# Final normalisation tail shared among vector, scalar and GpSimd engines, and the first expert's gather moved to other PSUM banks

A Trainium2 kernel in raw Bass, reviewed for correctness before it was run.

## The reference

~~~python
import math
import jax, jax.numpy as jnp
from jax import lax
import numpy as np
D_MODEL = 1024
BATCH = 1
SEQ = 256
DEPTH = 2
D_RNN = D_MODEL
N_LRU_BLOCKS = 8
LRU_BLOCK = D_RNN // N_LRU_BLOCKS
CONV_WIDTH = 4
CONV_PAD_LEFT = 1
LRU_C = 8.0
HEAD_DIM = 64
HEADS_PER_GROUP = 4
WINDOWS = (128, 512, 2048)
DILATIONS = (1, 4, 16)
N_GROUPS = len(WINDOWS)
N_ATT_HEADS = N_GROUPS * HEADS_PER_GROUP
ATT_WIDTH = N_ATT_HEADS * HEAD_DIM
ATT_OUT = HEADS_PER_GROUP * HEAD_DIM
ROT_DIM = HEAD_DIM // 4
ROPE_THETA = 500000.0
BAND_BLOCK = 64
N_BRANCHES = 2
IN_WIDTH = 2 * D_RNN + 3 * ATT_WIDTH + N_BRANCHES * D_MODEL
D_FF = 2816
N_EXPERTS = 8
TOP_K = 2
D_EXPERT = 3584
N_DENSE = (DEPTH + 1) // 2
N_MOE = DEPTH // 2
RMS_EPS = 1e-6
kernel_name = "hybrid_rglru_dilated_attn_moe_encoder"
def rms_norm(x, g):
    xf = x.astype(jnp.float32)
    y = xf * lax.rsqrt(jnp.mean(xf * xf, axis=-1, keepdims=True) + RMS_EPS)
    return (y * g.astype(jnp.float32)).astype(x.dtype)
def rotary_tables(seq_len):
    pos = jnp.arange(seq_len, dtype=jnp.float32)
    inv_freq = ROPE_THETA ** (-jnp.arange(0, ROT_DIM, 2, dtype=jnp.float32) / ROT_DIM)
    ang = pos[:, None] * inv_freq[None, :]
    return jnp.cos(ang), jnp.sin(ang)
def partial_rotary(t, cos, sin):
    half = ROT_DIM // 2
    rot = t[..., :ROT_DIM].astype(jnp.float32)
    t1, t2 = rot[..., :half], rot[..., half:]
    c, s = cos[None, :, None, :], sin[None, :, None, :]
    rotated = jnp.concatenate([t1 * c - t2 * s, t2 * c + t1 * s], axis=-1).astype(t.dtype)
    return jnp.concatenate([rotated, t[..., ROT_DIM:]], axis=-1)
def centred_depthwise_conv(x, w, b):
    S = x.shape[1]
    xp = jnp.pad(x, ((0, 0), (CONV_PAD_LEFT, CONV_WIDTH - 1 - CONV_PAD_LEFT), (0, 0)))
    y = b
    for j in range(CONV_WIDTH):
        y = y + xp[:, j:j + S] * w[j]
    return y
def _linear_scan_combine(left, right):
    a_l, b_l = left
    a_r, b_r = right
    return a_l * a_r, a_r * b_l + b_r
def rg_lru_direction(xc, w_r, b_r, w_i, b_i, lam, reverse):
    B, S, _ = xc.shape
    xb = xc.reshape(B, S, N_LRU_BLOCKS, LRU_BLOCK)
    r = jax.nn.sigmoid(jnp.einsum('bsnc,ncd->bsnd', xb, w_r.astype(jnp.float32)).reshape(B, S, D_RNN) + b_r)
    i = jax.nn.sigmoid(jnp.einsum('bsnc,ncd->bsnd', xb, w_i.astype(jnp.float32)).reshape(B, S, D_RNN) + b_i)
    log_a = -LRU_C * r * jax.nn.softplus(-lam.astype(jnp.float32))
    a = jnp.exp(log_a)
    u = jnp.sqrt(-jnp.expm1(2.0 * log_a)) * (i * xc)
    if reverse:
        a, u = jnp.flip(a, axis=1), jnp.flip(u, axis=1)
    _, h = lax.associative_scan(_linear_scan_combine, (a, u), axis=1)
    if reverse:
        h = jnp.flip(h, axis=1)
    return h
def dilated_band_attention(q, k, v, dilation, half_keys):
    B, S, H, Dh = q.shape
    L = S // dilation
    def by_residue(t):
        return t.reshape(B, L, dilation, H, Dh).transpose(0, 2, 1, 3, 4)
    qs, ks, vs = by_residue(q), by_residue(k), by_residue(v)
    C = math.gcd(L, BAND_BLOCK)
    nb = L // C
    W = C + 2 * half_keys
    pad = ((0, 0), (0, 0), (half_keys, half_keys), (0, 0), (0, 0))
    kp, vp = jnp.pad(ks, pad), jnp.pad(vs, pad)
    idx = (jnp.arange(nb) * C)[:, None] + jnp.arange(W)[None, :]
    kb = kp[:, :, idx].astype(jnp.float32)
    vb = vp[:, :, idx].astype(jnp.float32)
    qb = qs.reshape(B, dilation, nb, C, H, Dh).astype(jnp.float32)
    s = jnp.einsum('brnqhd,brnkhd->brnhqk', qb, kb) * (HEAD_DIM ** -0.5)
    rel = jnp.arange(W)[None, :] - half_keys - jnp.arange(C)[:, None]
    band = jnp.abs(rel) <= half_keys
    kpos = idx - half_keys
    in_range = (kpos >= 0) & (kpos < L)
    mask = band[None, :, :] & in_range[:, None, :]
    s = jnp.where(mask[None, None, :, None, :, :], s, -jnp.inf)
    lse = jax.nn.logsumexp(s, axis=-1)
    p = jnp.exp(s - lse[..., None])
    o = jnp.einsum('brnhqk,brnkhd->brnqhd', p, vb)
    o = o.reshape(B, dilation, L, H, Dh).transpose(0, 2, 1, 3, 4).reshape(B, S, H, Dh)
    lse = lse.transpose(0, 1, 2, 4, 3).reshape(B, dilation, L, H).transpose(0, 2, 1, 3).reshape(B, S, H)
    return o, lse
def hybrid_mixer(h, w_in, conv_w, conv_b, w_rgate, b_rgate, w_igate, b_igate, lru_lambda,
                 w_proj_lru, w_proj_att, w_out, cos, sin):
    B, S, _ = h.shape
    z = h @ w_in
    cuts = [int(c) for c in np.cumsum([D_RNN, D_RNN, ATT_WIDTH, ATT_WIDTH, ATT_WIDTH])]
    x_rnn, y_gate, q, k, v, g = jnp.split(z, cuts, axis=-1)
    xc = centred_depthwise_conv(x_rnn, conv_w, conv_b).astype(jnp.float32)
    h_fwd = rg_lru_direction(xc, w_rgate[0], b_rgate[0], w_igate[0], b_igate[0], lru_lambda[0], False)
    h_bwd = rg_lru_direction(xc, w_rgate[1], b_rgate[1], w_igate[1], b_igate[1], lru_lambda[1], True)
    lru = ((h_fwd + h_bwd) * jax.nn.gelu(y_gate.astype(jnp.float32), approximate=True)).astype(h.dtype)
    branch_lru = lru @ w_proj_lru
    q = partial_rotary(q.reshape(B, S, N_ATT_HEADS, HEAD_DIM), cos, sin)
    k = partial_rotary(k.reshape(B, S, N_ATT_HEADS, HEAD_DIM), cos, sin)
    v = v.reshape(B, S, N_ATT_HEADS, HEAD_DIM)
    outs, lses = [], []
    for grp in range(N_GROUPS):
        sl = slice(grp * HEADS_PER_GROUP, (grp + 1) * HEADS_PER_GROUP)
        o, lse = dilated_band_attention(q[:, :, sl], k[:, :, sl], v[:, :, sl],
                                        DILATIONS[grp], WINDOWS[grp] // (2 * DILATIONS[grp]))
        outs.append(o)
        lses.append(lse)
    mix = jax.nn.softmax(jnp.stack(lses, axis=0), axis=0)
    att = jnp.sum(mix[..., None] * jnp.stack(outs, axis=0), axis=0)
    branch_att = att.reshape(B, S, ATT_OUT).astype(h.dtype) @ w_proj_att
    gates = jax.nn.sigmoid(g.astype(jnp.float32)).reshape(B, S, N_BRANCHES, D_MODEL)
    merged = gates[:, :, 0] * branch_lru.astype(jnp.float32) + gates[:, :, 1] * branch_att.astype(jnp.float32)
    return merged.astype(h.dtype) @ w_out
def swiglu(h, w_gate, w_up, w_down):
    return (jax.nn.silu(h @ w_gate) * (h @ w_up)) @ w_down
def moe_swiglu(h, w_router, w_gate, w_up, w_down):
    logits = (h @ w_router).astype(jnp.float32)
    top_val, top_idx = lax.top_k(logits, TOP_K)
    top_w = jax.nn.softmax(top_val, axis=-1)
    combine = jnp.sum(jax.nn.one_hot(top_idx, N_EXPERTS, dtype=jnp.float32) * top_w[..., None], axis=-2)
    out = jnp.zeros(h.shape, jnp.float32)
    for e in range(N_EXPERTS):
        y = swiglu(h, w_gate[e], w_up[e], w_down[e]).astype(jnp.float32)
        out = out + combine[..., e:e + 1] * y
    return out.astype(h.dtype)
def setup_inputs(seed: int = 0) -> dict:
    key = jax.random.key(seed)
    ks = jax.random.split(key, 24)
    f32 = jnp.float32
    def nrm(k, shape, fan_in):
        return jax.random.normal(k, shape, f32) * (fan_in ** -0.5)
    u = jax.random.uniform(ks[10], (DEPTH, 2, D_RNN), f32, 0.9, 0.999)
    a0 = u ** (1.0 / LRU_C)
    lru_lambda = jnp.log(a0) - jnp.log1p(-a0)
    return {
        "x": jax.random.normal(ks[0], (BATCH, SEQ, D_MODEL), f32),
        "norm_mix_g": 1.0 + 0.02 * jax.random.normal(ks[1], (DEPTH, D_MODEL), f32),
        "w_in": nrm(ks[2], (DEPTH, D_MODEL, IN_WIDTH), D_MODEL),
        "conv_w": nrm(ks[3], (DEPTH, CONV_WIDTH, D_RNN), CONV_WIDTH),
        "conv_b": 0.02 * jax.random.normal(ks[4], (DEPTH, D_RNN), f32),
        "w_rgate": nrm(ks[5], (DEPTH, 2, N_LRU_BLOCKS, LRU_BLOCK, LRU_BLOCK), LRU_BLOCK),
        "b_rgate": 0.02 * jax.random.normal(ks[6], (DEPTH, 2, D_RNN), f32),
        "w_igate": nrm(ks[7], (DEPTH, 2, N_LRU_BLOCKS, LRU_BLOCK, LRU_BLOCK), LRU_BLOCK),
        "b_igate": 0.02 * jax.random.normal(ks[8], (DEPTH, 2, D_RNN), f32),
        "lru_lambda": lru_lambda,
        "w_proj_lru": nrm(ks[11], (DEPTH, D_RNN, D_MODEL), D_RNN),
        "w_proj_att": nrm(ks[12], (DEPTH, ATT_OUT, D_MODEL), ATT_OUT),
        "w_out": nrm(ks[13], (DEPTH, D_MODEL, D_MODEL), D_MODEL),
        "norm_ffn_g": 1.0 + 0.02 * jax.random.normal(ks[14], (DEPTH, D_MODEL), f32),
        "w_dense_gate": nrm(ks[15], (N_DENSE, D_MODEL, D_FF), D_MODEL),
        "w_dense_up": nrm(ks[16], (N_DENSE, D_MODEL, D_FF), D_MODEL),
        "w_dense_down": nrm(ks[17], (N_DENSE, D_FF, D_MODEL), D_FF),
        "w_router": nrm(ks[18], (N_MOE, D_MODEL, N_EXPERTS), D_MODEL),
        "w_exp_gate": nrm(ks[19], (N_MOE, N_EXPERTS, D_MODEL, D_EXPERT), D_MODEL),
        "w_exp_up": nrm(ks[20], (N_MOE, N_EXPERTS, D_MODEL, D_EXPERT), D_MODEL),
        "w_exp_down": nrm(ks[21], (N_MOE, N_EXPERTS, D_EXPERT, D_MODEL), D_EXPERT),
        "final_norm_g": 1.0 + 0.02 * jax.random.normal(ks[22], (D_MODEL,), f32),
    }
def reference(x, norm_mix_g, w_in, conv_w, conv_b, w_rgate, b_rgate, w_igate, b_igate, lru_lambda,
              w_proj_lru, w_proj_att, w_out, norm_ffn_g, w_dense_gate, w_dense_up, w_dense_down,
              w_router, w_exp_gate, w_exp_up, w_exp_down, final_norm_g):
    cos, sin = rotary_tables(x.shape[1])
    for layer in range(DEPTH):
        hn = rms_norm(x, norm_mix_g[layer])
        x = x + hybrid_mixer(hn, w_in[layer], conv_w[layer], conv_b[layer], w_rgate[layer], b_rgate[layer],
                             w_igate[layer], b_igate[layer], lru_lambda[layer], w_proj_lru[layer],
                             w_proj_att[layer], w_out[layer], cos, sin)
        hn = rms_norm(x, norm_ffn_g[layer])
        j = layer // 2
        if layer % 2 == 0:
            x = x + swiglu(hn, w_dense_gate[j], w_dense_up[j], w_dense_down[j])
        else:
            x = x + moe_swiglu(hn, w_router[j], w_exp_gate[j], w_exp_up[j], w_exp_down[j])
    return rms_norm(x, final_norm_g)
_drawn_inputs = setup_inputs
def setup_inputs(seed=0):
    import zlib
    import numpy as np
    out = dict(_drawn_inputs(seed))
    spreads = {}
    factors = {'b_rgate': 3.326, 'b_igate': 2.945, 'final_norm_g': 2.824}
    for name, (base, spread) in spreads.items():
        noise = np.random.default_rng([zlib.crc32(name.encode()), seed]).standard_normal(out[name].shape)
        drawn = base * np.exp(spread * noise) if base else spread * noise
        out[name] = __import__('jax').numpy.asarray(drawn.astype(out[name].dtype))
    for name, factor in factors.items():
        out[name] = (out[name] * factor).astype(out[name].dtype)
    return out
~~~

## The kernel before

This version passed the check below.

Parts that the change does not touch are left out, as marked.

~~~python
from contextlib import ExitStack
import numpy as np
import concourse.bass as bass
from concourse import mybir
F32 = mybir.dt.float32
F32R = mybir.dt.float32r
I32 = mybir.dt.int32
ALU = mybir.AluOpType
ACT = mybir.ActivationFunctionType
AX = mybir.AxisListType
P = 128
D = 1024
KT = D // P
T = 256
TB = T // P
DEPTH = 2
CB = 512
HEADS, SLOTS, GROUPS, DH = 12, 4, 3, 64
QK = 2 * HEADS * DH
VW = HEADS * DH
WINDOWS, DILATIONS = (128, 512, 2048), (1, 4, 16)
UNITS = TB * SLOTS
PAIRS = UNITS // 2
KEYS = T + 2 * P
RES = 4
F_DENSE, F_EXP, EXPERTS = 2816, 3584, 8
EPS = 1e-6
SCALE = DH ** -0.5
NEG = -1e30
PART = 2048
HALF = PART // 2
R = 6
H = 4
LAG = 3
MIXER = ([(("x", n), "n", i) for i in range(2) for n in range(2)]
# ... lines 36 to 40 left out
DSTEPS = F_DENSE // CB
STRIP = 32
GROUPS_E = 3
CAP = STRIP * GROUPS_E
QUADS = (512, 512, 512, 256)
# ... lines 46 to 61 left out
E_ORDER = expert_order()
E_PARTS = len(E_ORDER)
N_IN = E_ORDER.index(("down", 0, 0))
AFTER_QUAD = [E_ORDER.index(("in", q + 1, 0)) for q in range(len(QUADS) - 1)] + [N_IN]
TILE_AT = [sum(QUADS[:q]) // P for q in range(len(QUADS))]
AT_COMBINE = [2, 2, 4, 4]
HID_TURNS = TB * (P // STRIP) ** 2
PUT_OFF = 3
E_TURNS = 4
TURNED_H, TURNED_G = 6 * (P // STRIP), GROUPS_E * (P // STRIP)
# ... lines 72 to 177 left out
STEPS = schedule()
# ... lines 179 to 211 left out
HALF_AT, LAST_HALF, PAIR, FREED, KIND, TURN, N_TURN, N_HALF, HIGHS = tables()
STATIC_PARTS = N_HALF // 2
TOTAL_PARTS = STATIC_PARTS + EXPERTS * E_PARTS
assert E_PARTS % R == 0 and sum(QUADS) * 2 == F_EXP
WIDE = R + H
# ... lines 217 to 225 left out
PLACE, LANDED_AT, LOADS = wide_ring()
C_ID, C_IOTA, C_BEFORE, C_ONES = 0, P, 2 * P, 3 * P
C_MASK = 4 * P
C_COS = C_MASK + TB * KEYS
C_SIN = C_COS + TB * 8
C_LOW = C_SIN + TB * 8
C_END = C_LOW + EXPERTS * EXPERTS
V_CONVW = 0
V_CONVB = V_CONVW + DEPTH * 4 * KT
V_BR = V_CONVB + DEPTH * KT
V_BI = V_BR + DEPTH * 2 * KT
V_LAM = V_BI + DEPTH * 2 * KT
V_ROUTER = V_LAM + DEPTH * 2 * KT
V_END = V_ROUTER + KT * EXPERTS
def build(nc, stream, gates_w, x_in, norms, consts_in, vecs_in, out, tokens, table):
    with ExitStack() as ctx:
        def keep(name, shape, dt=F32, into=ctx):
            return into.enter_context(nc.sbuf_tensor(name, shape, dt))
        def sem(name):
            return ctx.enter_context(nc.semaphore(name))
# ... lines 246 to 258 left out
        NC = DEPTH * 2 * KT
# ... lines 260 to 332 left out
        bank = [ctx.enter_context(nc.psum_tensor(f"bank{i}", [P, CB], F32)) for i in range(4)]
        mid = ctx.enter_context(nc.psum_tensor("mid", [P, 2, CB], F32))
        turn = [ctx.enter_context(nc.psum_tensor(f"turn{i}", [P, CB], F32)) for i in range(2)]
# ... lines 336 to 431 left out
        g_full = sem("gather_full")
        g_ready = sem("gathered")
        rows_done = sem("first_bank_of_last_output")
        y_act = sem("output_scalar_steps")
        y_dve = sem("output_vector_steps")
        summed = sem("output_added")
        row_act = sem("output_rows_scalar_steps")
        row_dve = sem("output_rows_vector_steps")
        row_blank = sem("output_rows_blank")
        row_stored = sem("output_rows_stored")
        pick_s = sem("pick_steps")
        pick_ready = sem("picks_ready")
        pick_landed = [sem(f"pick_landed{i}") for i in range(2 * TB)]
        picked_added = sem("picked_added")
        zeroed = sem("zeroed")
        out_sem = sem("out_landed")
        final_sum = sem("final_squares_summed")
        idle_s = sem("root_table_fetched")
        done = sem("final_ready")
        def product_done(eng, key):
            eng.wait_ge(used, LAST_HALF[key])
        def bank_full(eng, idx):
            eng.wait_ge(turned, idx + 1)
        def bank_read(eng, idx):
            eng.wait_ge(turn_free[idx % 2], idx // 2 + 1)
        def split_hi(act, h):
            part = h // 2
            if h == 0:
                act.wait_ge(first_landed, 16)
# ... lines 461 to 466 left out
            nc.scalar.activation(w_hi[:, h % H, 0:n], raw[:, part % R, lo:lo + n],
                                 ACT.Copy).then_inc(hi_ready, 1)
        def split_lo(dve, h):
            part = h // 2
# ... lines 471 to 491 left out
        def x_done(eng, k, n, b):
            L = (k - 1) // 2
# ... lines 494 to 502 left out
        E_LAST = EXPERTS * E_PARTS
        ROUNDS = [0, EXPERTS, 2 * EXPERTS + 1]
# ... lines 505 to 511 left out
        FETCHES = [0, EXPERTS - 1, 2 * EXPERTS - 1]
        ENDS = ((0, 0, early[0]), (1, 0, early[1]), (0, 1, early[2]), (1, 1, late[0]))
# ... lines 514 to 517 left out
        def is_last(pas, e):
            return pas == 0 and type(e) is int and e == EXPERTS - 1
        def outputs_from(pas):
            return (-EXPERTS, 1, EXPERTS + 2)[pas]
        def turns_from(pas):
# ... lines 523 to 532 left out
        def _(sp):
            def load(slot_, part):
                sp.dma_start(raw[:, slot_, :], stream[part, :, :]).then_inc(landed[slot_], 16)
            def load_x(n):
                sp.dma_start(x[:, :, xslice(n)], x_in.rearrange("(b p) d -> p b d", p=P)[:, :, xslice(n)]
                             ).then_inc(s_x[n], 16)
            load_x(0)
            sp.dma_start(raw[:, 0, 0:HALF], stream[0, :, 0:HALF]).then_inc(first_landed, 16)
            sp.dma_start(raw[:, 0, HALF:PART], stream[0, :, HALF:PART]).then_inc(landed[0], 16)
            load_x(1)
            for i in range(1, R):
                load(i, i)
            with sp.Fori(1, STATIC_PARTS // R) as j:
                for i in range(R):
                    sp.wait_ge(lo_ready, 2 * R * j + 2 * (i + 1) - 2 * R)
                    load(i, j * R + i)
            for part in range(STATIC_PARTS // R * R, STATIC_PARTS + R):
                sp.wait_ge(lo_ready, 2 * (part - R + 1))
                load(part % R, part)
            def expert_loads(u0):
                with sp.Fori(0, EXPERTS - 1) as e:
                    for i in range(E_PARTS):
                        sp.wait_ge(used, u0 + i + 1 + e * E_PARTS)
                        load((STATIC_PARTS + i) % R, STATIC_PARTS + R + i + e * E_PARTS)
                for i in range(E_LAST - E_PARTS, E_LAST - R):
                    sp.wait_ge(used, u0 + i + 1)
                    load((STATIC_PARTS + i) % R, STATIC_PARTS + R + i)
            for m in range(R, E_LAST):
                sp.wait_ge(used, U0 if m < WIDE else U0 + m - WIDE + 1)
                sp.dma_start(wide[:, PLACE[m], :], stream[STATIC_PARTS + m, :, :]).then_inc(landed[PLACE[m]], 16)
            sp.wait_ge(route_ready, 1)
            n = sp.value_load(most_i[0:1, 0:1], min_val=0, max_val=T)
            with sp.If(n > CAP):
                for pas in (1, 2):
                    for i in range(R):
                        sp.wait_ge(used, U0 + pas * E_LAST)
                        load((STATIC_PARTS + i) % R, STATIC_PARTS + i)
                    expert_loads(U0 + pas * E_LAST)
            for b in range(TB):
                for n in range(2):
                    sp.wait_ge(done, 2 * b + n + 1)
                    sp.dma_start(out[b * P:(b + 1) * P, xslice(n)], xn[:, b, xslice(n)]).then_inc(out_sem, 16)
            sp.wait_ge(out_sem, 16 * 2 * TB)
        @block.gpsimd
        def _(pool):
            def load_gain(k):
                pool.dma_start(gain[:, :], norms[k:k + 1, :].to_broadcast([P, D])).then_inc(s_gain, 16)
            pool.wait_ge(landed[R - 1], 16)
            pool.dma_start(wg[:, :, :, :, :].rearrange("p a b n d -> p (a b n d)"),
                           gates_w[0, :, :]).then_inc(s_wg, 16)
            pool.dma_start(const[:, P:C_END], consts_in[:, P:C_END]).then_inc(s_const, 16)
            for s in STEPS:
                if s[0] == "xg" and s[2] == 1:
                    pool.wait_ge(xn_ready, 2 * TB * (s[1] + 1))
                    load_gain(s[1] + 1)
                elif s == ("evac", 0, ("out", 0)):
                    product_done(pool, (0, ("att", 0)))
                    pool.dma_start(wg[:, :, :, :, :].rearrange("p a b n d -> p (a b n d)"),
                                   gates_w[1, :, :]).then_inc(s_wg, 16)
            pool.wait_ge(ms_ready, 2 * DEPTH)
            nc.gpsimd.memset(slot[:, :, :], -1.0).then_inc(blank, 1)
            nc.gpsimd.memset(share[:, :, :], 0.0).then_inc(blank, 1)
            for blank_ in (selT, y_hi, y_lo):
                nc.gpsimd.memset(blank_[:, :].bitcast(F32), 0.0).then_inc(selT_ready, 1)
            pool.wait_ge(s_gain, 16 * 2 * DEPTH)
            pool.wait_ge(xs_ready, 2 * TB)
            pool.dma_start(tokens.rearrange("(b p) d -> p b d", p=P), xs[:, :, :]).then_inc(stored, 16)
            nc.gpsimd.memset(y_rows[:, :], 0.0).then_inc(row_blank, 1)
            pool.wait_ge(row_blank, 1)
            pool.dma_start(table[0:1, :], y_rows[0:1, :]).then_inc(row_stored, 16)
            pool.wait_ge(stored, 16)
            def fetch(n, e):
                pool.wait_ge(index_ready, n + 1 + e)
                nc.gpsimd.indirect_dma_start(fetched[0:CAP, :], None, tokens,
                                             bass.IndirectOffsetOnAxis(ap=index[0:CAP, 0:1], axis=0)).then_inc(rows_landed, 16)
            for e in range(EXPERTS - 1):
                if e:
                    pool.wait_ge(g_turned, TURNED_G * e)
                fetch(FETCHES[0], e)
                pool.wait_ge(row_act, 3 * (e + 1))
                pool.wait_ge(row_dve, e + 1)
                pool.dma_start(table[1 + e * CAP:1 + (e + 1) * CAP, :], y_rows[0:CAP, :]).then_inc(row_stored, 16)
            pool.wait_ge(row_stored, 16 * EXPERTS)
            pool.wait_ge(pick_ready, 2 * TB)
            for k in range(2):
                for b in range(TB):
                    nc.gpsimd.indirect_dma_start(picked[:, 2 * b + k, :], None, table,
                                                 bass.IndirectOffsetOnAxis(ap=pick_i[:, k, b:b + 1], axis=0)
                                                 ).then_inc(pick_landed[2 * b + k], 16)
            pool.wait_ge(route_ready, 1)
            n = pool.value_load(most_i[0:1, 0:1], min_val=0, max_val=T)
            with pool.If(n > CAP):
                for pas in (1, 2):
                    for e in range(EXPERTS):
                        pool.wait_ge(g_turned, TURNED_G * (FETCHES[pas] + e))
                        fetch(FETCHES[pas], e)
        @block.scalar
        def _(act):
            act.dma_start(gain_row, norms[0:1, :]).then_inc(s_gain0, 16)
            act.dma_start(const[:, 0:P], consts_in[:, 0:P]).then_inc(s_id, 16)
            act.dma_start(vec[:, :], vecs_in).then_inc(s_vec, 16)
            hi = [0]
            def turn_high(dst, src, idx):
                bank_full(act, idx)
                nc.scalar.activation(dst, src, ACT.Copy).then_inc(turn_hi, 1)
                hi[0] += 1
            ahead = [0]
            def split_half():
                if ahead[0] < N_HALF:
                    split_hi(act, ahead[0])
                ahead[0] += 1
            def square(k, n, b, place, ready=sq_sum):
                if n == 0 and b == 0 and k:
                    act.wait_ge(ms_ready, k)
                nc.scalar.activation(place, x[:, b, xslice(n)], ACT.Square,
# ... lines 648 to 651 left out
            for s in STEPS:
                kind = s[0]
                if kind == "sq":
                    _, k, n = s
                    if (k, n) == (0, 0):
                        continue
                    for n_ in range(2) if k == 0 else (n,):
                        if k == 0:
                            split_half()
                        for b in range(TB):
                            x_done(act, k, n_, b)
                            o = 4 * n_ + 2 * b
                            square(k, n_, b, xc[:, o:o + 2, :].rearrange("p n t -> p (n t)"))
                elif kind == "rs":
                    deviation(s[1])
# ... lines 667 to 679 left out
                elif kind == "evac":
# ... lines 681 to 686 left out
                    if what in ("x", "y", "qkv"):
                        product_done(act, key)
                        act.wait_ge(rstd_ready, 2 * L + 1)
                        if what == "y" and n == 0:
                            act.wait_ge(rope_done, 2 * (L + 1))
# ... lines 692 to 697 left out
                        nc.scalar.activation(dst, acc(p, 0)[:, 0:w], ACT.Copy,
                                             scale=rstd[:, 0:1]).then_inc(pair_free[p], 1)
                    elif what in ("g0", "g1"):
                        product_done(act, key)
# ... lines 702 to 706 left out
                        for b in range(TB):
                            dst = qk[:, b, xslice(n)] if what == "g1" else sg0[:, b, xslice(n)]
                            nc.scalar.activation(dst, acc(p, b), ACT.Copy,
                                                 scale=rstd[:, b:b + 1]).then_inc(pair_free[p], 1)
                    elif what == "gate":
                        product_done(act, key)
                        act.wait_ge(rstd_ready, 2)
                        w = CB if n < DSTEPS else 2 * P
                        if n >= 2:
# ... lines 716 to 747 left out
                elif kind == "la":
# ... lines 749 to 755 left out
                    for q in range(4):
                        n = 4 * hf + q
                        col = (L * 2 + d) * KT + n
                        nc.scalar.activation(root[:, q, :], rg[:, n, :], ACT.Tanh,
                                             scale=rate[:, 0, col:col + 1]).then_inc(tanh_ready, 1)
                elif kind == "router":
                    nc.scalar.activation(rw[:, 0, :], router, ACT.Copy).then_inc(rw_ready, 1)
                elif kind == "le":
                    _, L, d, hf = s
                    k = (L * 2 + d) * 2 + hf
                    act.wait_ge(tanh_ready, 4 * (k + 1))
                    for q in range(4):
                        n = 4 * hf + q
                        col = (L * 2 + d) * KT + n
                        nc.scalar.activation(rg[:, n, :], rg[:, n, :], ACT.Exp,
                                             scale=rate[:, 1, col:col + 1]).then_inc(decay_ready, 1)
                elif kind == "lb":
                    nc.scalar.activation(root[:, :, :], root[:, :, :], ACT.Sqrt).then_inc(sq_ready, 1)
                elif kind == "lf":
                    _, L, pr = s
                    act.wait_ge(lru_full, 4 * L + pr + 1)
                    nc.scalar.activation(lru_hi[:, 2 * pr:2 * pr + 2, :], gy[:, 2 * pr:2 * pr + 2, :],
                                         ACT.Copy).then_inc(lru_hi_ready, 1)
                elif kind == "tq":
                    idx = TURN[s]
                    bank_full(act, idx)
                    act.wait_ge(scanned, scans_done(s[1], 1, int(s[2] in (2, 3))))
                    nc.scalar.activation(qkT[:, s[2], :, :],
                                         turn[idx % 2][:, :].rearrange("p (a t) -> p a t", a=2),
                                         ACT.Copy).then_inc(turn_free[idx % 2], 1)
                elif kind == "am":
                    _, L, w = s
# ... lines 788 to 793 left out
                elif kind == "ap":
# ... lines 795 to 797 left out
                    for q in range(2):
                        idx = TURN[s] + q
                        bank_full(act, idx)
                        nc.scalar.activation(pt[q][:, :, :],
                                             turn[idx % 2][:, :].rearrange("p (a t) -> p a t", a=4),
                                             ACT.Copy).then_inc(turn_free[idx % 2], 1)
                elif kind == "av":
                    b, a = s[2] // 2, s[2] % 2
# ... lines 806 to 813 left out
                elif kind == "tc":
                    c = s[2]
                    act.wait_ge(hid_turned, HID_TURNS * (c + 1))
                    if c >= 2:
                        product_done(act, (0, ("down", c - 2, 1)))
                    nc.scalar.activation(hT_hi[c % 2][:, :, :], hidT[:, :, :], ACT.Copy).then_inc(turn_hi, 1)
                elif kind == "th":
                    c = s[2]
                    w = 4 if c < DSTEPS else 2
                    for b in range(TB):
                        idx = TURN[s] + b
                        if b == 0 and c >= 2:
                            product_done(act, (0, ("down", c - 2, 1)))
                        turn_high(hT_hi[c % 2][:, 0:w, b * P:(b + 1) * P],
                                  turn[idx % 2][:, 0:w * P].rearrange("p (k t) -> p k t", k=w), idx)
            act.wait_ge(rstd_ready, 2 * DEPTH)
            for n in range(2):
                for b in range(TB):
                    nc.scalar.activation(xs[:, b, xslice(n)], xn[:, b, xslice(n)], ACT.Copy,
                                         scale=rstd[:, b:b + 1]).then_inc(xs_ready, 1)
            act.wait_ge(top_ready, 1)
            nc.scalar.activation(lg[:, :, :], lg[:, :, :], ACT.Exp).then_inc(share_exp, 1)
            def experts(pas):
                u0 = U0 + pas * E_LAST
                y0 = outputs_from(pas)
                q0 = pas * EXPERTS * len(QUADS)
                def gathered():
                    if pas:
                        act.wait_ge(g_turned, TURNED_G * FETCHES[pas])
                    for j in range(2):
                        act.wait_ge(g_full, 2 * pas + j + 1)
                        nc.scalar.activation(gT[:, 4 * j:4 * j + 4, :],
                                             early[j][:, 0:4 * CAP].rearrange("p (k t) -> p k t", k=4),
                                             ACT.Copy).then_inc(g_ready, 1)
                def output(e):
                    act.wait_ge(used, u0 + e * E_PARTS)
                    nc.scalar.activation(y_hi[0:CAP, xslice(0)], turn[0][0:CAP, :], ACT.Copy).then_inc(y_act, 1)
                    nc.scalar.activation(yt[0:2 * STRIP, :], turn[1][2 * STRIP:P, :], ACT.Copy).then_inc(y_act, 1)
                    nc.scalar.activation(yt[2 * STRIP:CAP, :], turn[0][CAP:P, :], ACT.Copy).then_inc(y_act, 1)
                    act.wait_ge(y_dve, 3 * y0 + 2 + e * 3)
                    act.wait_ge(y_act, 4 * y0 + 3 + e * 4)
                    nc.scalar.activation(y_hi[0:CAP, xslice(1)], yt[0:CAP, :], ACT.Copy).then_inc(y_act, 1)
                def output_rows(e):
                    act.wait_ge(used, u0 + e * E_PARTS)
                    act.wait_ge(row_stored, 16 * e)
                    nc.scalar.activation(y_rows[0:CAP, xslice(0)], turn[0][0:CAP, :], ACT.Copy).then_inc(row_act, 1)
                    nc.scalar.activation(yt[0:2 * STRIP, :], turn[1][2 * STRIP:P, :], ACT.Copy).then_inc(row_act, 1)
                    nc.scalar.activation(y_rows[2 * STRIP:CAP, xslice(1)], turn[0][CAP:P, :],
                                         ACT.Copy).then_inc(row_act, 1)
                gathered()
                for e in each_expert(act, pas):
# ... lines 865 to 869 left out
                    elif e:
                        output_rows(e)
                    for q, w in enumerate(QUADS):
                        place = (early, late)[q % 2]
                        act.wait_ge(used, u0 + AFTER_QUAD[q] + e * E_PARTS)
                        if not is_first(pas, e) or q >= 2:
                            act.wait_ge(hT_turned, TURNED_H * (q0 + q - 1) + e * (TURNED_H * len(QUADS)))
                        nc.scalar.activation(eh[q % 2][:, 0, 0:w], place[0][:, 0:w],
                                             ACT.Silu).then_inc(e_silu, 1)
                        nc.scalar.activation(eh[q % 2][2 * STRIP:P, 1, 0:w], place[2][0:2 * STRIP, 0:w],
                                             ACT.Silu).then_inc(e_silu, 1)
            def last_deviation(b):
                act.wait_ge(ms_ready, 2 * DEPTH + b + 1)
                nc.scalar.activation(sd[:, b:b + 1], ms[:, b:b + 1], ACT.Sqrt).then_inc(sd_ready, 1)
            def ends(pas, between=False):
                y0 = outputs_from(pas)
                nc.scalar.activation(idle, ident[:, 0:1], ACT.Sqrt).then_inc(idle_s, 1)
                if pas == 0:
                    act.wait_ge(rows_done, 1)
                else:
                    act.wait_ge(used, U0 + (pas + 1) * E_LAST)
                nc.scalar.activation(yt[2 * STRIP:CAP, :], turn[0][CAP:P, :], ACT.Copy).then_inc(y_act, 1)
                act.wait_ge(used, U0 + (pas + 1) * E_LAST)
                nc.scalar.activation(yt[0:2 * STRIP, :], turn[1][2 * STRIP:P, :], ACT.Copy).then_inc(y_act, 3)
                for i, (b, n, _) in enumerate(ENDS):
                    if between and i == 3:
                        last_deviation(0)
                    act.wait_ge(summed, 4 * (y0 + EXPERTS) + i + 1)
                    square(2 * DEPTH, n, b, xn[:, b, xslice(n)], final_sum)
            most_reg = []
            experts(0)
            with act.If(most_reg[0] > CAP):
                ends(0)
                for pas in (1, 2):
                    experts(pas)
                    ends(pas)
                last_deviation(0)
                last_deviation(1)
            with act.Else():
                ends(0, between=True)
                last_deviation(1)
        @block.tensor
        def _(pe):
            def turn_bank(idx):
                if idx >= 2:
                    pe.wait_ge(turn_free[idx % 2], idx // 2)
                return turn[idx % 2]
            def gemm(key, part, hh, s_hi, s_lo, highs=0, banks=(), low=0):
                kind = KIND[key]
                kts, cols, width = {"n": (2, CB, 1), "h": (4, 2 * P, 1), "w": (1, CB, 2), "s": (2, CB, 2)}[kind]
                last_kt = (1 if (key, 1) not in HALF_AT else 2) * 2 * kts - 1
                if kind == "s":
                    last_kt = kts - 1
                if part == 0 and hh == 0:
                    for n in range(width):
                        if FREED[key][n]:
# ... lines 926 to 942 left out
                for rows in (cells[0::TB], cells[1::TB]) if by_rows else (cells,):
                    for kt, w, o_, t in rows:
                        nc.tensor.matmul(o_, s_hi[:, kt, t], w_hi[:, h % H, w], start=kt == 0, stop=False)
                    for idx in banks:
                        bank_read(pe, idx)
# ... lines 948 to 972 left out
            for s in STEPS:
# ... lines 974 to 1103 left out
                elif kind == "tm":
                    _, L, j = s
                    pe.wait_ge(merged, 2 * L + j + 1)
                    for b in range(TB):
                        idx = TURN[s] + b
                        t_ = turn_bank(idx)
                        for k in range(4):
                            kt = 4 * j + k
                            ins = nc.tensor.transpose(t_[:, k * P:(k + 1) * P],
                                                      qk[:, b, kt * P:(kt + 1) * P], ident)
                        ins.then_inc(turned, 1)
                    a_from[j] = TURN[s]
                    a_high[j] = HIGHS[s]
                elif kind == "th":
# ... lines 1118 to 1120 left out
                    for b in range(TB):
                        idx = TURN[s] + b
                        t_ = turn_bank(idx)
                        for k in range(w):
                            ins = nc.tensor.transpose(t_[:, k * P:(k + 1) * P],
                                                      hid[c % 2][:, b, k * P:(k + 1) * P], ident)
                        ins.then_inc(turned, 1)
            stay_busy(1)
            pe.wait_ge(logit_rows, 1)
            for b in range(TB):
                ins = nc.tensor.transpose(mid[:, 1, b * EXPERTS:(b + 1) * EXPERTS],
                                          lgT[:, b * P:(b + 1) * P], ident[0:EXPERTS, 0:EXPERTS])
            ins.then_inc(logit_full, 1)
            stay_busy(5)
            pe.wait_ge(mask_ready, 1)
            both = mask[:, :, :].rearrange("p b e -> p (b e)")
            nc.tensor.matmul(mid[:, 0, 0:TB * EXPERTS], before, both, start=True, stop=False)
            nc.tensor.matmul(mid[:, 0, EXPERTS:TB * EXPERTS], ones, mask[:, 0, :], start=False,
                             stop=True).then_inc(rank_full, 1)
            nc.tensor.matmul(late[0][:, 0:EXPERTS], ones, mask[:, 0, :], start=True, stop=False)
            nc.tensor.matmul(late[0][:, 0:EXPERTS], ones, mask[:, 1, :], start=False,
                             stop=True).then_inc(count_full, 1)
            stay_busy(1)
            def gather(j):
                for k in range(4):
                    kt = 4 * j + k
                    for b in range(TB):
                        ins = nc.tensor.matmul(early[j][:, k * CAP:(k + 1) * CAP], xs[:, b, kt * P:(kt + 1) * P],
                                               sel[:, b, :], start=b == 0, stop=b == TB - 1)
                ins.then_inc(g_full, 1)
            def combine(i):
                b, n = i // 2, i % 2
                rows = selT[:, b * P:(b + 1) * P]
                nc.tensor.matmul(turn[i % 2][:, :], rows, y_hi[:, xslice(n)], start=True, stop=False)
                nc.tensor.matmul(turn[i % 2][:, :], rows, y_lo[:, xslice(n)], start=False,
                                 stop=True).then_inc(e_turned, 1)
            def strip(s_):
                return slice(STRIP * s_, STRIP * (s_ + 1))
            def experts(pas):
                c0, y0 = ROUNDS[pas], outputs_from(pas)
                q0 = pas * EXPERTS * len(QUADS)
                def outputs_ready(e):
# ... lines 1163 to 1165 left out
                if pas:
                    pe.wait_ge(summed, 4 * y0)
                for j in range(2):
                    pe.wait_ge(xs_ready, TB * (j + 1))
                    gather(j)
                pe.wait_ge(route_ready, 1)
                for e in each_expert(pe, pas):
                    put_off = []
                    for i, (what, q, k0) in enumerate(E_ORDER):
                        for m, at_ in enumerate(AT_COMBINE):
                            if i == at_ and pas:
                                if m == 0:
                                    outputs_ready(e)
                                    pe.wait_ge(selT_ready, pas * EXPERTS + 3 + e)
                                if m >= 2:
                                    pe.wait_ge(summed, 4 * y0 + m - 1 + e * 4)
                                combine(m)
                        part_landed(pe, pas, i, e)
                        if pas == 0 and (e or i >= R):
                            w_ = wide[:, PLACE[e * E_PARTS + i], :]
                        else:
                            w_ = raw[:, (STATIC_PARTS + i) % R, :]
                        if what == "in":
                            place = (early, late)[q % 2]
                            w = QUADS[q]
                            if (q, k0) == (0, 0):
                                pe.wait_ge(g_ready, 2 * (pas + 1))
                                if not is_first(pas, e):
                                    pe.wait_ge(g_turned, TURNED_G * FETCHES[pas] + e * TURNED_G)
                            if q >= 2 and k0 == 0:
                                pe.wait_ge(e_hid, 2 * (q0 + q - 1) + e * (2 * len(QUADS)))
                            for kt in range(k0, k0 + CB // w):
                                o = (kt - k0) * 4 * w
                                g0, g1, u0, u1 = (w_[:, o + c * w:o + (c + 1) * w] for c in range(4))
                                for bank_, strips in zip(place, (((g0, 0), (g0, 1), (g0, 2), (g1, 0)),
                                                                 ((u0, 0), (u0, 1), (u0, 2), (u1, 0)),
                                                                 ((g1, 1), (g1, 2), (u1, 1), (u1, 2)))):
                                    for s_, (w_c, t_) in enumerate(strips):
                                        ins = nc.tensor.matmul(bank_[strip(s_), 0:w], gT[:, kt, strip(t_)], w_c,
                                                               start=kt == 0, stop=kt == KT - 1)
                        else:
                            if i == N_IN and pas:
                                pe.wait_ge(summed, 4 * y0 + 4 + e * 4)
                            elif i == N_IN and e:
                                pe.wait_ge(row_act, 3 * e)
                                pe.wait_ge(row_dve, e)
                            if k0 == 0:
                                pe.wait_ge(hT_turned, TURNED_H * (q0 + q + 1) + e * (TURNED_H * len(QUADS)))
                            first, last = i == N_IN, i == E_PARTS - 1
                            h_ = hT[:, TILE_AT[q] + k0, :]
                            for c in range(2):
                                n0, n1 = (w_[:, c * D + n * CB:c * D + (n + 1) * CB] for n in range(2))
                                for s_, (w_c, t_) in enumerate(((n0, 0), (n0, 1), (n0, 2), (n1, 2))):
                                    ins = nc.tensor.matmul(turn[0][strip(s_), :], h_[:, c * CAP + STRIP * t_:
                                                                                     c * CAP + STRIP * (t_ + 1)], w_c,
                                                           start=first and c == 0, stop=last and c == 1)
                            put_off.append((w_, h_, first, last))
                            if is_last(pas, e) and i >= E_PARTS - PUT_OFF:
                                if not last:
                                    continue
# ... lines 1226 to 1254 left out
        def _(dve):
# ... lines 1256 to 1266 left out
            def inverse_deviation(k):
# ... lines 1268 to 1271 left out
                dve.wait_ge(sd_ready, k + 1)
                nc.vector.reciprocal(rstd, sd).then_inc(rstd_ready, 1)
                dve.wait_ge(rstd_ready, k + 1)
            def rates(stage):
                r0, r1, r2 = rate[:, 0, :], rate[:, 1, :], rate[:, 2, :]
                TERMS = 9
# ... lines 1278 to 1309 left out
            for s in STEPS:
# ... lines 1311 to 1458 left out
                elif kind == "rope":
                    _, L, i = s
                    z = qk[:, :, :].rearrange("p b (h w) -> p b h w", w=DH)
                    NH = QK // DH
# ... lines 1463 to 1466 left out
                    W = TB * NH * 8
# ... lines 1468 to 1592 left out
            for b in range(TB):
                nc.vector.tensor_scalar(lg[:, b, :], mid[:, 1, b * EXPERTS:(b + 1) * EXPERTS],
                                        rstd[:, b:b + 1], None, ALU.mult).then_inc(chain, 1)
            links[0] += TB
            dve.wait_ge(chain, links[0])
# ... lines 1598 to 1642 left out
            def add_output(n, b, half, place, col):
                dve.wait_ge(e_turned, n)
                xs_ = x[:, b, xslice(half)]
                nc.vector.scalar_tensor_tensor(out=xs_, in0=place, scalar=share[:, b, col],
                                               in1=xs_, op0=ALU.mult, op1=ALU.add).then_inc(summed, 1)
            def experts(pas):
                y0 = outputs_from(pas)
# ... lines 1650 to 1788 left out
            def last_norm():
# ... lines 1790 to 1795 left out
                def inverse(b):
                    one = slice(b, b + 1)
                    dve.wait_ge(sd_ready, 2 * DEPTH + b + 1)
                    nc.vector.reciprocal(rstd[:, one], sd[:, one]).then_inc(rstd_ready, 1)
                    dve.wait_ge(rstd_ready, 2 * DEPTH + b + 1)
                def scaled(b, n):
                    nc.vector.scalar_tensor_tensor(
                        out=xn[:, b, xslice(n)], in0=x[:, b, xslice(n)], scalar=rstd[:, b:b + 1],
                        in1=gain[:, xslice(n)], op0=ALU.mult, op1=ALU.mult).then_inc(done, 1)
                mean(0)
                inverse(0)
                scaled(0, 0)
                mean(1)
                scaled(0, 1)
                inverse(1)
                scaled(1, 0)
                scaled(1, 1)
            most_reg = []
            experts(0)
            linked = links[0]
            with dve.If(most_reg[0] > CAP):
                ends(0)
                for pas in (1, 2):
                    nc.vector.tensor_scalar(slot[:, :, :], slot[:, :, :], -float(CAP), None,
                                            ALU.add).then_inc(zeroed, 1)
                    dve.wait_ge(zeroed, pas)
                    experts(pas)
                    ends(pas)
                last_norm()
            with dve.Else():
                links[0] = linked
                ends(0)
# ... lines 1828 to 1915 left out
def kernel(**inputs):
# ... lines 1917 to 1932 left out
    aps = [nc.dram_tensor(f"in_{k}", a.shape, mybir.dt.from_np(a.dtype), kind="ExternalInput").ap()
           for k, a in arrays.items()]
    out = nc.dram_tensor("out_x", (T, D), F32, kind="ExternalOutput").ap()
    tokens = nc.dram_tensor("tokens", (T, D), F32, kind="Internal").ap()
    table = nc.dram_tensor("table", (1 + (EXPERTS - 1) * CAP, D), F32, kind="Internal").ap()
# ... lines 1938 to 1941 left out
~~~

## The change

The end of the kernel is shortened. GpSimd multiplies the second token block by the final gain while the squares and the root are still being computed, so only a per-row scale remains, done by VectorE for one quarter and ScalarE for the other, and ScalarE sends the last quarter out itself. At the start of the expert phase the gathered tokens go to `late[1]` and `late[2]` instead of `early[0]` and `early[1]`. The first expert's first products can then start in `early` once half of the gathered tokens have been copied out.

~~~diff
--- before.py
+++ after.py
@@ -444,8 +444,10 @@
         pick_landed = [sem(f"pick_landed{i}") for i in range(2 * TB)]
         picked_added = sem("picked_added")
         zeroed = sem("zeroed")
         out_sem = sem("out_landed")
+        gained = sem("last_block_times_gain")
+        last_done = sem("last_quarter_ready")
         final_sum = sem("final_squares_summed")
         idle_s = sem("root_table_fetched")
         done = sem("final_ready")
         def product_done(eng, key):
@@ -567,12 +569,11 @@
                     for i in range(R):
                         sp.wait_ge(used, U0 + pas * E_LAST)
                         load((STATIC_PARTS + i) % R, STATIC_PARTS + i)
                     expert_loads(U0 + pas * E_LAST)
-            for b in range(TB):
-                for n in range(2):
-                    sp.wait_ge(done, 2 * b + n + 1)
-                    sp.dma_start(out[b * P:(b + 1) * P, xslice(n)], xn[:, b, xslice(n)]).then_inc(out_sem, 16)
+            for i, (b, n) in enumerate(((0, 0), (0, 1), (1, 0))):
+                sp.wait_ge(done, i + 1)
+                sp.dma_start(out[b * P:(b + 1) * P, xslice(n)], xn[:, b, xslice(n)]).then_inc(out_sem, 16)
             sp.wait_ge(out_sem, 16 * 2 * TB)
         @block.gpsimd
         def _(pool):
             def load_gain(k):
@@ -620,13 +621,21 @@
                                                  bass.IndirectOffsetOnAxis(ap=pick_i[:, k, b:b + 1], axis=0)
                                                  ).then_inc(pick_landed[2 * b + k], 16)
             pool.wait_ge(route_ready, 1)
             n = pool.value_load(most_i[0:1, 0:1], min_val=0, max_val=T)
+            def times_gain(pas):
+                for n_ in range(2):
+                    pool.wait_ge(summed, 4 * (outputs_from(pas) + EXPERTS) + 2 * n_ + 2)
+                    nc.gpsimd.tensor_tensor(picked[:, 0, xslice(n_)], x[:, 1, xslice(n_)], gain[:, xslice(n_)],
+                                            ALU.mult).then_inc(gained, 1)
             with pool.If(n > CAP):
                 for pas in (1, 2):
                     for e in range(EXPERTS):
                         pool.wait_ge(g_turned, TURNED_G * (FETCHES[pas] + e))
                         fetch(FETCHES[pas], e)
+                times_gain(2)
+            with pool.Else():
+                times_gain(0)
         @block.scalar
         def _(act):
             act.dma_start(gain_row, norms[0:1, :]).then_inc(s_gain0, 16)
             act.dma_start(const[:, 0:P], consts_in[:, 0:P]).then_inc(s_id, 16)
@@ -842,9 +851,9 @@
                         act.wait_ge(g_turned, TURNED_G * FETCHES[pas])
                     for j in range(2):
                         act.wait_ge(g_full, 2 * pas + j + 1)
                         nc.scalar.activation(gT[:, 4 * j:4 * j + 4, :],
-                                             early[j][:, 0:4 * CAP].rearrange("p (k t) -> p k t", k=4),
+                                             late[1 + j][:, 0:4 * CAP].rearrange("p (k t) -> p k t", k=4),
                                              ACT.Copy).then_inc(g_ready, 1)
                 def output(e):
                     act.wait_ge(used, u0 + e * E_PARTS)
                     nc.scalar.activation(y_hi[0:CAP, xslice(0)], turn[0][0:CAP, :], ACT.Copy).then_inc(y_act, 1)
@@ -880,8 +889,15 @@
                                              ACT.Silu).then_inc(e_silu, 1)
             def last_deviation(b):
                 act.wait_ge(ms_ready, 2 * DEPTH + b + 1)
                 nc.scalar.activation(sd[:, b:b + 1], ms[:, b:b + 1], ACT.Sqrt).then_inc(sd_ready, 1)
+            def last_quarter():
+                act.wait_ge(gained, 2)
+                act.wait_ge(rstd_ready, 2 * DEPTH + 2)
+                nc.scalar.activation(xn[:, 1, xslice(1)], picked[:, 0, xslice(1)], ACT.Copy,
+                                     scale=rstd[:, 1:2]).then_inc(last_done, 1)
+                act.wait_ge(last_done, 1)
+                act.dma_start(out[P:2 * P, xslice(1)], xn[:, 1, xslice(1)]).then_inc(out_sem, 16)
             def ends(pas, between=False):
                 y0 = outputs_from(pas)
                 nc.scalar.activation(idle, ident[:, 0:1], ACT.Sqrt).then_inc(idle_s, 1)
                 if pas == 0:
@@ -904,11 +920,13 @@
                     experts(pas)
                     ends(pas)
                 last_deviation(0)
                 last_deviation(1)
+                last_quarter()
             with act.Else():
                 ends(0, between=True)
                 last_deviation(1)
+                last_quarter()
         @block.tensor
         def _(pe):
             def turn_bank(idx):
                 if idx >= 2:
@@ -1144,9 +1162,9 @@
             def gather(j):
                 for k in range(4):
                     kt = 4 * j + k
                     for b in range(TB):
-                        ins = nc.tensor.matmul(early[j][:, k * CAP:(k + 1) * CAP], xs[:, b, kt * P:(kt + 1) * P],
+                        ins = nc.tensor.matmul(late[1 + j][:, k * CAP:(k + 1) * CAP], xs[:, b, kt * P:(kt + 1) * P],
                                                sel[:, b, :], start=b == 0, stop=b == TB - 1)
                 ins.then_inc(g_full, 1)
             def combine(i):
                 b, n = i // 2, i % 2
@@ -1187,10 +1205,11 @@
                             w_ = raw[:, (STATIC_PARTS + i) % R, :]
                         if what == "in":
                             place = (early, late)[q % 2]
                             w = QUADS[q]
+                            if q == 0 and k0 in (0, 4):
+                                pe.wait_ge(g_ready, 2 * pas + 1 + k0 // 4)
                             if (q, k0) == (0, 0):
-                                pe.wait_ge(g_ready, 2 * (pas + 1))
                                 if not is_first(pas, e):
                                     pe.wait_ge(g_turned, TURNED_G * FETCHES[pas] + e * TURNED_G)
                             if q >= 2 and k0 == 0:
                                 pe.wait_ge(e_hid, 2 * (q0 + q - 1) + e * (2 * len(QUADS)))
@@ -1807,10 +1826,11 @@
                 scaled(0, 0)
                 mean(1)
                 scaled(0, 1)
                 inverse(1)
-                scaled(1, 0)
-                scaled(1, 1)
+                dve.wait_ge(gained, 1)
+                nc.vector.tensor_scalar(xn[:, 1, xslice(0)], picked[:, 0, xslice(0)], rstd[:, 1:2], None,
+                                        ALU.mult).then_inc(done, 1)
             most_reg = []
             experts(0)
             linked = links[0]
             with dve.If(most_reg[0] > CAP):
~~~

## The check

The check is the build for the chip, then a run in the instruction-level simulator with its race detector on. The run must end, and the outputs must be finite and agree with the reference within bounds. The ways it can end:

A. it passes
B. a data race: two accesses to the same memory (SBUF, PSUM or DRAM) that nothing orders, a PSUM bank conflict among them
C. a semaphore race: a wait that different increments can meet, or an increment or clear that is not ordered with a wait and can change what the wait sees
D. deadlock or hang: instructions wait on each other for ever, whether the build finds the cycle, the simulator stops, or the run times out
E. NaN or inf turns up in an output or on the way
F. wrong values: finite, but they differ from the reference by more than the check allows
G. a read of memory that was never written or still holds another tile's data, or an access out of bounds
H. the build refuses the kernel: no space, an operand or instruction that the hardware rules do not allow, or a check of the builder such as low-precision accumulation
I. the chip stops the program with an error

## The review, before the run

**Reuse of `picked[:, 0, :]`.** The indirect DMA fills it, VectorE reads it for block 0, and GpSimd now overwrites it.
- `times_gain` waits `summed` at `4 * (outputs_from(pas) + EXPERTS) + 2 * n_ + 2`. For pass 0 `outputs_from` is -8, so the waits are 2 and 4. For pass 2 they are 74 and 76, which matches 4 + 36 + 32 earlier increments.
- `ENDS` orders the quarters (0,0), (1,0), (0,1), (1,1). Count 2 makes `x[:, 1]` half 0 final, and count 4 makes half 1 final.
- ScalarE squares each quarter straight after its `summed` step, so the picked rows must already be in `x` by then. The read of `picked[:, 0]` half 0 is therefore behind count 1 and half 1 behind count 3, both covered.
- The DMA write is ordered through `pick_landed`, VectorE and `summed`. The read itself is in a left-out part, so an alias of `picked` cannot be excluded outright. It was already live during the last expert, though.

**`gain`.** The last load is `load_gain(4)`. GpSimd waits `s_gain` at `16 * 2 * DEPTH` = 64, four loads, long before `times_gain`. Nothing writes it later.

**`xn`.**
- Quarter (1,1) first holds ScalarE's discarded squares. `last_deviation(1)` waits `ms_ready` at 6, which follows those squares, before `last_quarter` writes the quarter.
- Quarter (1,0) is written by VectorE after `inverse(1)`, as before.
- `last_quarter` waits `gained` 2 and `rstd_ready` `2 * DEPTH + 2` = 6. That is four earlier norms plus two `inverse` calls.
- It waits `last_done` before its DMA reads the result.

**Output counts.** `done` now gets three increments, in the order (0,0), (0,1), (1,0), and SP waits 1, 2, 3 in that order. `out_sem` receives 3 × 16 from SP and 16 from ScalarE. Its only wait is for the full 64, so no partial set can satisfy it.

**Branches and deadlock.** GpSimd takes the same `n > CAP` test and increments `gained` twice on either side. VectorE and ScalarE wait on `gained` only after the last `summed`, and `times_gain` waits only on `summed`. There is no cycle.

**Gather banks.** The gather uses 4 × 96 = 384 columns, inside the 512 of a bank.
- `late[0]` holds the expert counts and is skipped.
- `late[1]` and `late[2]` are probably the two halves of `mid`, which held rank and logits. VectorE reads both to build `sel`, and the gather needs `sel`. The wait for it must be among the left-out lines of `experts`, where `c0` is used. A VectorE read of the rank after `sel` would race. The pre-blanked `slot` suggests that the rank is copied to SBUF once.
- The first quad runs one `kt` per part because `CB // 512` is 1, so `k0` goes from 0 to 7. `k0` = 0 waits `2 * pas + 1`, and `gT[:, 0:4]` is then ready. `k0` = 4 waits `2 * pas + 2`, which covers `gT[:, 4:8]`.
- Quad 1 is the next writer of `late[1]` and `late[2]`. It comes after the `k0` = 4 wait, so ScalarE's copies are over.
- While ScalarE reads `late[2]`, TensorE writes only `early`, a different bank.
- In later passes `pe.wait_ge(summed, 4 * y0)` still protects `early` and `late[0]`. Readers of `late[1]` and `late[2]` finished before the down products.

**Legality and numerics.** An fp32 GpSimd `tensor_tensor` touches SBUF only, as the Trainium skill's GPSIMD page requires. Copy with a per-partition scale and `tensor_scalar` by `rstd` are used elsewhere in the kernel. `(x * gain) * rstd` differs from the old order by rounding only. All operands have been written.

The place that deserves the least trust is the earlier write into `late[1]` and `late[2]`, together with whatever left-out VectorE or TensorE code still uses those banks around the first expert.

A 83%, B 8%, C 2%, D 2%, E 0.5%, F 1.5%, G 1%, H 1.5%, I 0.5%

Forecast: A

## The result

The version passed the check. It also gave the right result on a Trainium2 chip.

## Which parts matter

Each of these was run through the same check:

- the change without its part at lines 1191 to 1812 (from `if (q, k0) == (0, 0):`) of the kernel before: failed with a data race ("RaceCondition: Single-core race (core 0) / WRITE(xn) without proper synchronization with prior op WRITE(xn) which is DVE instruction #1885, but this WRITE is only synchronized with DVE instructions through #1883. / Prior Instruction I-17480 : DVE TensorScalarPtr out=[dt.float32@xn_set+1536:[[2048, 128], [1, 512]]] in=[dt.float32@x_set+1536:[[2048, 128], [1, 512]], dt.float32@small_set+5:[[64, 128], [1, 1]], dt.float32@gain_set+512:[[1024, 128], [1, 512]]] op0=AluOpType.mult reverse0=False op1=AluOpType.mult reverse1=False apply_transpose=False is_tensor_")

## Why

**The quarter `xn[:, 1, xslice(1)]` has one final writer, and the run with a part left out shows that this matters.** ScalarE now writes it in `last_quarter`, after `act.wait_ge(gained, 2)` and `act.wait_ge(rstd_ready, 2 * DEPTH + 2)`. The second wait is for count 6, the reciprocal in `inverse(1)`.

In the old tail VectorE ran `scaled(1, 0)` and `scaled(1, 1)` after that reciprocal, and nothing in `last_quarter` waits for either. With the part at lines 1191 to 1812 left out, those two calls stay. The check then reported a `WRITE(xn)` against a prior VectorE write at `xn_set+1536`. That offset is 1 × 1024 + 512, so block 1, half 1, the target of `scaled(1, 1)`. The report says the later write is synchronised only through #1883, while the prior one is #1885. This fits a wait that ends at the reciprocal, with the two scaling operations behind it. Taking them out closes the race.

**The GpSimd product reads `x` when it is final.** `times_gain` waits `summed` at 2 and 4 in pass 0, where `outputs_from` gives -8. With the order in `ENDS`, count 2 completes `x[:, 1]` half 0 and count 4 completes half 1. A wait one lower on the first half would admit the product after only (0,0). That slip was not run. For pass 2 the waits are 74 and 76, and 4 × (10 + 8) + 4 = 76 matches the last count.

**`picked[:, 0]` is free by then.** Its rows belong to block 0, whose halves are complete at counts 1 and 3 in the same order. This holds if the rows enter `x` no later than those counts. The lines that read them are left out.

**The output counts agree.** `done` receives (0,0), (0,1), (1,0), and SP now waits 1, 2, 3. Had SP kept its fourth wait, `done` would have stopped at 3 and SP would have waited for ever (not run). `out_sem` reaches 64 from three SP stores and one ScalarE store. The ScalarE store waits `last_done`, which its own activation raises.

**The split wait on `g_ready` follows the data.** Quad 0 is 512 wide, so each part holds one `kt`. At `k0` 0 the wait is `2 * pas + 1`, which covers `gT[:, 0:4]`. At `k0` 4 it is `2 * pas + 2`, which covers the rest. Without the second wait TensorE could read `gT[:, 4:8]` before ScalarE's copy (not run).

The early start is possible because the gather no longer uses `early`, so ScalarE's copy of the second half reads a bank that quad 0 does not write. The `k0` 4 wait also precedes quad 1, the next writer of `late`. The run with the part left out restored the stricter old `g_ready` wait along with the VectorE tail, so it says nothing about the split wait alone.

**What stays open.** The definitions of `early` and `late`, the read of the rank bank and the wait for `sel` are in left-out lines; the passing run supports their order but does not show the lines. Whether the inputs took the `n > CAP` branch is not shown, so the pass 1 and 2 counts rest on arithmetic.

## On a chip

The version also gave the right result on a Trainium2 chip, though the number of runs and the branch taken are not shown. A simulator pass alone leaves the real timing of PSUM accesses open: the Trainium skill's page "PSUM — Partial Sum Buffer" says colliding reads can return wrong data, near the edge of the overlap even without an error. That the split gather stays clear of this rests on the code's use of different banks and its `g_full` and `g_ready` waits, and on the left-out lines that order earlier readers of `late[1]` and `late[2]`.

## The review in hindsight

The forecast was right. The deciding steps were the `summed` counts set against the order in `ENDS`, the `done` and `out_sem` totals, and the observation that one `kt` per part makes the `k0` 4 wait cover `gT[:, 4:8]`.

The treatment of `xn` was thinner. "Quarter (1,1) first holds ScalarE's discarded squares" closes one earlier writer. The review did not say that VectorE's old `scaled(1, 1)` would also have collided, since the wait on `rstd_ready` ends before it. The run with a part left out shows that its removal carries the ordering.

The statement that readers of `late[1]` and `late[2]` "finished before the down products" was made without quoting a line. The wait on `hT_turned` before each quad's first down product is the visible support, and it bounds that quad's own readers: the wait before quad 0's down products does not cover quad 3's readers of `late`. Those are covered by quad 3's own wait, which TensorE still passes before the next pass's gather. The lines that raise `hT_turned` are left out. The review marked as inference several other points that hung on left-out lines, such as the wait for `sel`, and gave B the largest chance after A.

## What to carry to other kernels

When the last write of a buffer moves to another engine, check that the old engine's write is gone, or that the new writer waits for an increment that covers that write. A wait on an earlier result of the old engine does not cover what it issues afterwards: in the run with a part left out, a wait on the reciprocal left a later VectorE write to the same quarter unordered, and the check reported a race.
